# A change to a kernel

A Trainium2 kernel in Tile. Each change is traced through the code before it is run; then its result is given, and at the end why.

## The inputs

From the reference program:

~~~python
D_MODEL = 1024
BATCH = 1
SEQ = 128
DEPTH = 1
DEC_BATCH = 1
DEC_SEQ = 512
PAST_LEN = 128
GRID_W = 64
N_FOURIER_GROUPS = 4
FOURIER_GROUP_W = 128
D_FOURIER = N_FOURIER_GROUPS * FOURIER_GROUP_W
N_HEADS = 4
DK_HEAD = 128
DV_HEAD = 256
DK_TOT = N_HEADS * DK_HEAD
DV_TOT = N_HEADS * DV_HEAD
GATE_RANK = 16
GATE_TEMP = 16.0
CHUNK = 32
D_FF = 2816
N_MOD = 9
RMS_EPS = 1e-6
POS_BASE = 10000.0
IN_COLS = D_FOURIER + 2 * DK_TOT + 2 * DV_TOT + 2 * GATE_RANK + 2 * D_MODEL
kernel_name = "hybrid_fnet_gla_macaron_dit_step"
_drawn_inputs = setup_inputs
def setup_inputs(seed: int = 0) -> dict:
    key = jax.random.key(seed)
    ks = jax.random.split(key, 32)
    L, D = DEPTH, D_MODEL
    def nrm(k, shape, scale):
        return jax.random.normal(k, shape, jnp.float32) * scale
    def gain(k, shape):
        return 1.0 + 0.02 * jax.random.normal(k, shape, jnp.float32)
    st_shape = (DEC_BATCH, L, N_HEADS, DK_HEAD, DV_HEAD)
    return {
        "x_prompt": nrm(ks[0], (BATCH, SEQ, D), 1.0),
        "x_sample": nrm(ks[1], (DEC_BATCH, DEC_SEQ, D), 1.0),
        "state_gla_fwd": nrm(ks[2], st_shape, 1.0),
        "state_gla_bwd": nrm(ks[3], st_shape, 1.0),
        "c": nrm(ks[4], (DEC_BATCH, D), 1.0),
        "c_ctx": nrm(ks[5], (D,), 1.0),
        "w_ada": nrm(ks[6], (L, D, N_MOD * D), D ** -0.5),
        "b_ada": nrm(ks[7], (L, N_MOD * D), 0.02),
        "norm_ffn1": gain(ks[8], (L, D)),
        "w_ffn1_gate": nrm(ks[9], (L, D, D_FF), D ** -0.5),
        "w_ffn1_up": nrm(ks[10], (L, D, D_FF), D ** -0.5),
        "w_ffn1_down": nrm(ks[11], (L, D_FF, D), D_FF ** -0.5),
        "norm_mix": gain(ks[12], (L, D)),
        "w_in": nrm(ks[13], (L, D, IN_COLS), D ** -0.5),
        "w_alpha_fwd": nrm(ks[14], (L, GATE_RANK, DK_TOT), GATE_RANK ** -0.5),
        "b_alpha_fwd": nrm(ks[15], (L, DK_TOT), 0.1),
        "w_alpha_bwd": nrm(ks[16], (L, GATE_RANK, DK_TOT), GATE_RANK ** -0.5),
        "b_alpha_bwd": nrm(ks[17], (L, DK_TOT), 0.1),
        "gla_norm": gain(ks[18], (L, DV_TOT)),
        "w_proj_fourier": nrm(ks[19], (L, D_FOURIER, D), D_FOURIER ** -0.5),
        "w_proj_gla": nrm(ks[20], (L, DV_TOT, D), DV_TOT ** -0.5),
        "w_out": nrm(ks[21], (L, D, D), D ** -0.5),
        "norm_ffn2": gain(ks[22], (L, D)),
        "w_ffn2_gate": nrm(ks[23], (L, D, D_FF), D ** -0.5),
        "w_ffn2_up": nrm(ks[24], (L, D, D_FF), D ** -0.5),
        "w_ffn2_down": nrm(ks[25], (L, D_FF, D), D_FF ** -0.5),
        "final_norm": gain(ks[26], (D,)),
    }
def setup_inputs(seed=0):
    import zlib
    import numpy as np
    out = dict(_drawn_inputs(seed))
    spreads = {}
    factors = {'state_gla_fwd': 58.955,
     'state_gla_bwd': 49.054,
     'norm_ffn1': 6.811,
     'norm_mix': 3.625,
     'gla_norm': 34.552,
     'norm_ffn2': 20.63,
     'final_norm': 7.837,
     'b_alpha_bwd': 2.691}
    for name, (base, spread) in spreads.items():
        noise = np.random.default_rng([zlib.crc32(name.encode()), seed]).standard_normal(out[name].shape)
        drawn = base * np.exp(spread * noise) if base else spread * noise
        out[name] = __import__('jax').numpy.asarray(drawn.astype(out[name].dtype))
    for name, factor in factors.items():
        out[name] = (out[name] * factor).astype(out[name].dtype)
    return out
~~~

## The kernel

This version passes the check below.

~~~python
from contextlib import ExitStack
import concourse.bass as bass
import concourse.tile as tile
from concourse import mybir
from concourse._compat import with_exitstack
F32 = mybir.dt.float32
F32R = mybir.dt.float32r
U32 = mybir.dt.uint32
AF = mybir.ActivationFunctionType
ALU = mybir.AluOpType
P = 128
D = 1024
KD = 8
NL = 512
NC = 128
N = NL + NC
NH = N // 2
TT = N // P
DFF = 2816
H = 4
DV = 256
EPS = 1e-6
C_F, C_Q, C_K, C_V, C_R, C_A, C_G = 0, 512, 1024, 1536, 2560, 3584, 3616
NPAGES = 26
@with_exitstack
def trunk_kernel(ctx: ExitStack, tc: tile.TileContext, I, O):
    nc = tc.nc
    V, S, G, T, SP = nc.vector, nc.scalar, nc.gpsimd, nc.tensor, nc.sync
    const = ctx.enter_context(tc.tile_pool(name="const", bufs=1))
    pgs = ctx.enter_context(tc.tile_pool(name="pgs", bufs=NPAGES))
    wraw = ctx.enter_context(tc.tile_pool(name="wraw", bufs=2))
    wspl = ctx.enter_context(tc.tile_pool(name="wspl", bufs=4))
    small = ctx.enter_context(tc.tile_pool(name="small", bufs=2))
    psmm = ctx.enter_context(tc.tile_pool(name="psmm", bufs=2, space=bass.MemoryType.PSUM))
    pssc = ctx.enter_context(tc.tile_pool(name="pssc", bufs=1, space=bass.MemoryType.PSUM))
    pssm = ctx.enter_context(tc.tile_pool(name="pssm", bufs=2, space=bass.MemoryType.PSUM))
    dpool = ctx.enter_context(tc.tile_pool(name="dpool", bufs=1, space=bass.MemoryType.DRAM))
    uid = [0]
    def page(dt=F32):
        uid[0] += 1
        return pgs.tile([P, 2, N], dt, tag="pg", name=f"pg{uid[0]}")
    def mm_ps():
        uid[0] += 1
        return psmm.tile([P, 2, 512], F32, tag="mm", name=f"mm{uid[0]}")
    def sc_ps():
        uid[0] += 1
        return pssc.tile([P, 2, 512], F32, tag="sc", name=f"sc{uid[0]}")
    def sm_ps():
        uid[0] += 1
        return pssm.tile([P, 512], F32, tag="sm", name=f"sm{uid[0]}")
    def sm_tile(shape, tag, dt=F32):
        uid[0] += 1
        return small.tile(shape, dt, tag=tag, name=f"{tag}{uid[0]}")
    def load(w, r0, nk, c0, cols):
        uid[0] += 1
        raw = wraw.tile([P, 2048], F32, tag="wraw", name=f"wraw{uid[0]}")
        v = raw[:, 0:nk * cols].rearrange("p (k c) -> p k c", k=nk)
        SP.dma_start(out=v, in_=w[r0:r0 + nk * P, c0:c0 + cols].rearrange("(k p) c -> p k c", p=P))
        return v
    def split(hi, lo, src):
        S.activation(out=hi, in_=src, func=AF.Copy)
        V.tensor_tensor(out=lo, in0=src, in1=hi.bitcast(F32), op=ALU.subtract)
    def wsplit(src):
        nk, cols = src.shape[1], src.shape[2]
        uid[0] += 1
        t = wspl.tile([P, 2, 1152], F32R, tag="wspl", name=f"wspl{uid[0]}")
        hi = t[:, 0, 0:nk * cols].rearrange("p (k c) -> p k c", k=nk)
        lo = t[:, 1, 0:nk * cols].rearrange("p (k c) -> p k c", k=nk)
        split(hi, lo, src)
        return hi, lo
    def gemm_part(ps, w, acts, k, hf, nk):
        for ti, (a, b) in enumerate(((0, 0), (0, 1), (1, 0))):
            T.matmul(out=ps[:, hf, 0:NH], lhsT=w[a][:, k, :], rhs=acts[k][:, b, hf * NH:(hf + 1) * NH],
                     start=(k == 0 and ti == 0), stop=(k == nk - 1 and ti == 2))
    def gemm_w(ps, w, acts, hfs=(0, 1)):
        nk = len(acts)
        for k in range(nk):
            for ti, (a, b) in enumerate(((0, 0), (0, 1), (1, 0))):
                for hf in hfs:
                    T.matmul(out=ps[:, hf, 0:NH], lhsT=w[a][:, k, :], rhs=acts[k][:, b, hf * NH:(hf + 1) * NH],
                             start=(k == 0 and ti == 0), stop=(k == nk - 1 and ti == 2))
    def gemm_group(pss, ws, acts, by_half):
        nk = len(acts)
        for hf in range(2) if by_half else (None,):
            for k in range(nk):
                for ps, w in zip(pss, ws):
                    for h in (range(2) if hf is None else (hf,)):
                        gemm_part(ps, w, acts, k, h, nk)
    def ps_flat(ps):
        return ps[:, :, 0:NH]
    def halves(ap):
        return ap.rearrange("p (h n) -> p h n", h=2)
    SEGS = ((0, 0, 0, NH), (0, 1, NH, NL - NH), (1, 1, NL, NC))
    def ps_seg(ps, seg):
        _, hf, c0, n = seg
        o = c0 - hf * NH
        return ps[:, hf, o:o + n]
    def mm3(out, lhs, rhs, start=True, stop=True):
        T.matmul(out=out, lhsT=lhs[0], rhs=rhs[0], start=start, stop=False)
        T.matmul(out=out, lhsT=lhs[0], rhs=rhs[1], start=False, stop=False)
        T.matmul(out=out, lhsT=lhs[1], rhs=rhs[0], start=False, stop=stop)
    ident = const.tile([P, P + 1], F32, name="ident")
    SP.dma_start(out=ident, in_=I["k_id"])
    ones1 = ident[:, P:P + 1]
    ident = ident[:, 0:P]
    vec = page()
    rows = (("c", 8), ("c_ctx", 8), ("b_ada", 72), ("norm_ffn1", 8), ("norm_mix", 8), ("norm_ffn2", 8),
            ("b_alpha_fwd", 4), ("b_alpha_bwd", 4))
    vr = {}
    r = 0
    for name, n in rows:
        src = I[name]
        src = src.rearrange("a (r p) -> (a r) p", p=P) if len(src.shape) == 2 else src.rearrange("(r p) -> r p", p=P)
        SP.dma_start(out=vec[r:r + n, 0, 0:P], in_=src)
        vr[name] = r
        r += n
    ps = sm_ps()
    T.transpose(out=ps[:, 0:r], in_=vec[0:r, 0, 0:P], identity=ident[0:r, 0:r])
    vecT = const.tile([P, 128], F32, name="vecT")
    V.tensor_copy(vecT[:, 0:r], ps[:, 0:r])
    cs = const.tile([P, KD, 32], F32, name="cs")
    V.memset(cs, 0.0)
    S.activation(out=cs[:, :, 0:2].rearrange("p k r -> p r k"),
                 in_=vecT[:, 0:2 * KD].rearrange("p (r k) -> p r k", r=2), func=AF.Silu)
    negh = const.tile([P, 8], F32, name="negh")
    V.memset(negh, -0.5)
    mod = const.tile([P, 9, KD, 2], F32, name="mod")
    def ada(i, t0=0, nt=KD):
        cols = nt * P
        kp = D // cols
        ps = sm_ps()
        for k0 in range(0, KD, kp):
            raw = page().rearrange("p a n -> p (a n)")[:, 0:D].rearrange("p (k c) -> p k c", k=kp)
            SP.dma_start(out=raw, in_=I["w_ada"][k0 * P:(k0 + kp) * P, i * D + t0 * P:i * D + t0 * P + cols]
                         .rearrange("(k p) c -> p k c", p=P))
            for k in range(kp):
                wv = raw[:, k, :].rearrange("p (t j c) -> p j t c", j=4, c=32)
                for j in range(4):
                    T.matmul(out=ps[32 * j:32 * j + 32, 0:nt * 32].rearrange("p (t c) -> p t c", c=32),
                             lhsT=cs[:, k0 + k, :], rhs=wv[:, j],
                             start=(k0 + k == 0), stop=(k0 + k == KD - 1), tile_position=(0, 32 * j))
        tmp = sm_tile([P, KD * 32], "junk")
        V.transpose(out=tmp[:, 0:nt * 32], in_=ps[:, 0:nt * 32])
        c0 = vr["b_ada"] + i * KD + t0
        V.tensor_tensor(out=mod[:, i, t0:t0 + nt, :], in0=tmp[:, 0:nt * 32].rearrange("p (t c) -> p t c", c=32)[:, :, 0:2],
                        in1=vecT[:, c0:c0 + nt].unsqueeze(2).broadcast_to([P, nt, 2]), op=ALU.add)
    gsc = {}
    def make_gsc(stage, norm, t0=0, nt=KD):
        if stage not in gsc:
            gsc[stage] = const.tile([P, KD, 2], F32, name=f"gsc{stage}")
        c0 = vr[norm] + t0
        g = vecT[:, c0:c0 + nt].unsqueeze(2).broadcast_to([P, nt, 2])
        V.scalar_tensor_tensor(out=gsc[stage][:, t0:t0 + nt], in0=mod[:, 3 * stage + 1, t0:t0 + nt], scalar=1.0, in1=g,
                               op0=ALU.add, op1=ALU.mult)
    pos = page()
    posf = pos.rearrange("p a n -> p (a n)")
    SP.dma_start(out=posf[:, 0:4 * 72], in_=I["k_pos"])
    prow = posf[:, 0:32].rearrange("p (t r) -> p t r", t=4)
    pcol = posf[:, 32:32 + 256].rearrange("p (t c) -> p t c", t=4)
    xin = []
    for t in range(TT):
        pg = page()
        xt = pg.rearrange("p a n -> p (a n)")[:, 0:D]
        src = I["x_sample"][0, t * P:(t + 1) * P, :] if t < 4 else I["x_prompt"][0, :, :]
        SP.dma_start(out=xt, in_=src)
        xin.append(xt)
    xpg = [page() for _ in range(4)]
    X = [xpg[k // 2][:, k % 2, :] for k in range(KD)]
    for k in range(KD):
        ps = mm_ps()
        for t in range(TT):
            T.transpose(out=ps[:, t // 4, (t % 4) * P:(t % 4 + 1) * P], in_=xin[t][:, k * P:(k + 1) * P], identity=ident)
        lat = X[k][:, 0:NL].rearrange("p (r c) -> p r c", r=8)
        pe = (prow[:, k, :].unsqueeze(2).broadcast_to([P, 8, 64]) if k < 4
              else pcol[:, k - 4, :].unsqueeze(1).broadcast_to([P, 8, 64]))
        V.tensor_tensor(out=lat, in0=ps[:, 0, :].rearrange("p (r c) -> p r c", r=8), in1=pe, op=ALU.add)
        S.activation(out=X[k][:, NL:N], in_=ps[:, 1, 0:NC], func=AF.Copy)
    GB = 64
    NG = NH // GB
    HSEG = (((0, 0, NH),), ((0, NH, NL), (1, NL, N)))
    class Norm:
        def __init__(self, stage):
            self.stage = stage
            self.acc = page()
            self.hs = []
        def add(self, X, k, hf):
            a, b = hf * NH, (hf + 1) * NH
            if k == 0:
                S.activation(out=self.acc[:, 0, a:b], in_=X[k][:, a:b], func=AF.Square)
            else:
                sq = sm_tile([P, NH], "sqh")
                S.activation(out=sq, in_=X[k][:, a:b], func=AF.Square)
                V.tensor_tensor(out=self.acc[:, 0, a:b], in0=self.acc[:, 0, a:b], in1=sq, op=ALU.add)
        def stats(self, hf):
            a = hf * NH
            ps = sm_ps()
            for g in range(NG):
                T.matmul(out=ps[0:GB, g:g + 1], lhsT=self.acc[:, 0, a + g * GB:a + (g + 1) * GB], rhs=ones1,
                         start=True, stop=True)
            ms = sm_tile([P, 8], "ms")
            V.tensor_scalar(out=ms[0:GB, 0:NG], in0=ps[0:GB, 0:NG], scalar1=1.0 / D, scalar2=EPS,
                            op0=ALU.mult, op1=ALU.add)
            rs = sm_tile([P, 8], "rs")
            G.tensor_tensor(out=rs[0:GB, 0:NG], in0=ms[0:GB, 0:NG], in1=negh[0:GB, 0:NG], op=ALU.pow)
            rbp = page()
            rb = rbp.rearrange("p a n -> p (a n)")[0:GB, 0:NG * P].rearrange("p (g c) -> p g c", g=NG)
            V.tensor_copy(rb, rs[0:GB, 0:NG].unsqueeze(2).broadcast_to([GB, NG, P]))
            self.R = sm_ps()
            for g in range(NG):
                T.matmul(out=self.R[:, g * GB:(g + 1) * GB], lhsT=rb[:, g, :], rhs=ident[0:GB, 0:GB], start=True, stop=True)
        def apply(self, X, hf, ks=range(KD)):
            g, sh = gsc[self.stage], mod[:, 3 * self.stage]
            for k in ks:
                if len(self.hs) <= k:
                    self.hs.append(page(F32R))
                h = self.hs[k]
                t = sm_tile([P, NH], "hn")
                for r, a, b in HSEG[hf]:
                    o = a - hf * NH
                    V.scalar_tensor_tensor(out=t[:, o:o + b - a], in0=X[k][:, a:b], scalar=g[:, k, r:r + 1],
                                           in1=self.R[:, o:o + b - a], op0=ALU.mult, op1=ALU.mult)
                    S.activation(out=h[:, 0, a:b], in_=t[:, o:o + b - a], func=AF.Identity, bias=sh[:, k, r:r + 1])
                for r, a, b in HSEG[hf]:
                    o = a - hf * NH
                    V.scalar_tensor_tensor(out=h[:, 1, a:b], in0=t[:, o:o + b - a], scalar=sh[:, k, r:r + 1],
                                           in1=h[:, 0, a:b].bitcast(F32), op0=ALU.add, op1=ALU.subtract)
    def add_gated(ps, gate, X, k, hf):
        for r, a, b in HSEG[hf]:
            o = a - hf * NH
            V.scalar_tensor_tensor(out=X[k][:, a:b], in0=ps[:, hf, o:o + b - a], scalar=gate[:, k, r:r + 1],
                                   in1=X[k][:, a:b], op0=ALU.mult, op1=ALU.add)
    def halved(wd, r0, acts, gate, X, each, after):
        nk = len(acts)
        for hf in range(2):
            for mp in range(4):
                rd = load(wd, r0, nk, mp * 256, 256)
                for m in range(2):
                    k = 2 * mp + m
                    w = wsplit(rd[:, :, m * P:(m + 1) * P])
                    ps = mm_ps()
                    gemm_w(ps, w, acts, (hf,))
                    add_gated(ps, gate, X, k, hf)
                    each(k, hf)
            after(hf)
    def ffn(hs, wg, wu, wd, gate, X, by_half, each, after, fill=()):
        fill = list(fill)
        def finish(pg, pu, hid):
            g = sm_tile([P, N], "g")
            S.activation(out=halves(g), in_=ps_flat(pg), func=AF.Silu)
            t = sm_tile([P, N], "t")
            V.tensor_tensor(out=halves(t), in0=ps_flat(pu), in1=halves(g), op=ALU.mult)
            h = page(F32R)
            split(h[:, 0, :], h[:, 1, :], t)
            hid.append(h)
        for f0, nf in ((0, 8), (8, 8), (16, 6)):
            hid = []
            for fp in range(nf // 2):
                c0 = (f0 + 2 * fp) * P
                rg = load(wg, 0, KD, c0, 256)
                ru = load(wu, 0, KD, c0, 256)
                w = [wsplit(raw[:, :, f * P:(f + 1) * P]) for f in range(2) for raw in (rg, ru)]
                if f0 == 0 and fp == 0:
                    p = [mm_ps(), mm_ps(), sc_ps()]
                    gemm_group(p, w[0:3], hs, by_half)
                    finish(p[0], p[1], hid)
                    pu = mm_ps()
                    gemm_w(pu, w[3], hs)
                    finish(p[2], pu, hid)
                else:
                    for f in range(2):
                        pg = mm_ps()
                        gemm_w(pg, w[2 * f], hs)
                        pu = mm_ps()
                        gemm_w(pu, w[2 * f + 1], hs)
                        finish(pg, pu, hid)
                if fill:
                    fill.pop(0)()
            if f0 == 16:
                halved(wd, f0 * P, hid, gate, X, each, after)
                continue
            for mp in range(4):
                rd = load(wd, f0 * P, nf, mp * 256, 256)
                for m in range(2):
                    w = wsplit(rd[:, :, m * P:(m + 1) * P])
                    pd = mm_ps()
                    gemm_w(pd, w, hid)
                    for hf in range(2):
                        add_gated(pd, gate, X, 2 * mp + m, hf)
    def half_gate(i):
        t = const.tile([P, KD, 2], F32, name=f"hg{i}")
        V.tensor_scalar(out=t, in0=mod[:, i], scalar1=0.5, scalar2=None, op0=ALU.mult)
        return t
    nm = Norm(0)
    for hf in range(2):
        for k in range(KD):
            nm.add(X, k, hf)
    for q in range(2):
        ada(1, 4 * q, 4)
        ada(0, 4 * q, 4)
        make_gsc(0, "norm_ffn1", 4 * q, 4)
    nm.stats(0)
    nm1 = nm.R
    nm.stats(1)
    Rs = (nm1, nm.R)
    for k in range(KD):
        for hf in range(2):
            nm.R = Rs[hf]
            nm.apply(X, hf, (k,))
    hg = []
    def ada_fill(i):
        def f():
            ada(i)
            if i == 2:
                hg.append(half_gate(2))
            if i == 4:
                make_gsc(1, "norm_mix")
            if i == 7:
                make_gsc(2, "norm_ffn2")
            if i == 8:
                hg.append(half_gate(8))
        return f
    ada_fill(2)()
    nm2 = Norm(1)
    def after1(hf):
        nm2.stats(hf)
        nm2.apply(X, hf)
    ffn(nm.hs, I["w_ffn1_gate"], I["w_ffn1_up"], I["w_ffn1_down"], hg[0], X, False,
        lambda k, hf: nm2.add(X, k, hf), after1, [ada_fill(i) for i in (4, 3, 5, 7, 6, 8)])
    h2 = nm2.hs
    xd = dpool.tile([P, KD, N], F32, name="xd")
    for j in range(4):
        SP.dma_start(out=xd[:, 2 * j:2 * j + 2, :], in_=xpg[j])
    mk = const.tile([P, 8, P], F32, name="mk")
    SP.dma_start(out=mk, in_=I["k_msk"])
    eye = mk[:, 0, :]
    masks = mk
    w_in = I["w_in"]
    glp = page()
    glan = glp.rearrange("p a n -> p (a n)")[:, 0:D]
    SP.dma_start(out=glan, in_=I["gla_norm"][0, :].partition_broadcast(P))
    alp = page()
    alrT = alp[0:48, 0, :]
    wal = alp[0:48, 1, 0:512]
    SP.dma_start(out=wal[0:16, :], in_=I["w_alpha_fwd"])
    SP.dma_start(out=wal[32:48, :], in_=I["w_alpha_bwd"])
    def tok_weights(c0, n):
        out = []
        for k0 in (0, 4):
            hi, lo = wsplit(load(w_in, k0 * P, 4, c0, n))
            out += [(hi[:, i, :], lo[:, i, :]) for i in range(4)]
        return out
    def tok_gemm(ps_out, w, t):
        for k in range(KD):
            for ti, (a, b) in enumerate(((0, 0), (0, 1), (1, 0))):
                T.matmul(out=ps_out, lhsT=h2[k][:, a, t * P:(t + 1) * P], rhs=w[k][b],
                         start=(k == 0 and ti == 0), stop=(k == KD - 1 and ti == 2))
    def tok_page():
        return page().rearrange("p a n -> p (a n)").rearrange("p (t c) -> p t c", t=TT)
    def gate_r(dst, src, hd):
        S.activation(out=dst, in_=src, func=AF.Silu)
        V.tensor_tensor(out=dst, in0=dst, in1=glan[:, hd * DV:(hd + 1) * DV], op=ALU.mult)
    g_last = tok_page()
    alr = sm_tile([P, TT, 48], "sqh")
    V.memset(alr[:, :, 16:32], 0.0)
    w = tok_weights(C_R + (H - 1) * DV, DV + 32)
    for t in range(TT):
        ps = sm_ps()
        tok_gemm(ps[:, 0:DV + 32], w, t)
        V.tensor_copy(alr[:, t, 0:16], ps[:, DV:DV + 16])
        V.tensor_copy(alr[:, t, 32:48], ps[:, DV + 16:DV + 32])
        gate_r(g_last[:, t, :], ps[:, 0:DV], H - 1)
    ps = mm_ps()
    for t in range(TT):
        T.transpose(out=ps[0:48, t // 4, (t % 4) * P:(t % 4 + 1) * P], in_=alr[:, t, :], identity=ident)
    V.tensor_copy(alrT, ps.rearrange("p a n -> p (a n)")[0:48, 0:N])
    QS = 2.0 * float(P) ** -0.5
    oT = [page() for _ in range(4)]
    oTt = [oT[e // 2][:, e % 2, :] for e in range(8)]
    def head(hd):
        qk = page()
        for i, c0 in ((0, C_Q), (1, C_K)):
            raw = load(w_in, 0, KD, c0 + hd * P, P)
            w = wsplit(raw)
            ps = mm_ps()
            gemm_w(ps, w, h2)
            S.activation(out=halves(qk[:, i, :]), in_=ps_flat(ps), func=AF.Copy, scale=QS if i == 0 else 1.0)
        q2, kk = qk[:, 0, :], qk[:, 1, :]
        vt = tok_page()
        w = tok_weights(C_V + hd * DV, DV)
        for t in range(TT):
            ps = sm_ps()
            tok_gemm(ps[:, 0:DV], w, t)
            S.activation(out=vt[:, t, :], in_=ps[:, 0:DV], func=AF.Copy)
        gt = g_last
        if hd != H - 1:
            gt = tok_page()
            w = tok_weights(C_R + hd * DV, DV)
            for t in range(TT):
                ps = sm_ps()
                tok_gemm(ps[:, 0:DV], w, t)
                gate_r(gt[:, t, :], ps[:, 0:DV], hd)
        tot = page()
        t1 = page()
        t2 = page()
        for dr, bn in ((0, "b_alpha_fwd"), (1, "b_alpha_bwd")):
            ps = mm_ps()
            for hf in range(2):
                T.matmul(out=ps[:, hf, 0:NH], lhsT=wal[32 * dr:32 * dr + 16, hd * P:(hd + 1) * P],
                         rhs=alrT[32 * dr:32 * dr + 16, hf * NH:(hf + 1) * NH],
                         start=True, stop=True)
            bias = vecT[:, vr[bn] + hd:vr[bn] + hd + 1]
            V.tensor_scalar(out=halves(t1[:, dr, :]), in0=ps_flat(ps), scalar1=bias, scalar2=0.0, op0=ALU.add, op1=ALU.min)
            S.activation(out=halves(t2[:, dr, :]), in_=ps_flat(ps), func=AF.Abs, bias=bias)
        S.activation(out=t2, in_=t2, func=AF.Exp, scale=-1.0)
        S.activation(out=t2, in_=t2, func=AF.Ln, bias=1.0)
        V.tensor_tensor(out=t1, in0=t1, in1=t2, op=ALU.subtract)
        S.activation(out=tot, in_=t1, func=AF.Exp, scale=1.0 / 16.0)
        R = page()
        L = page()
        V.scalar_tensor_tensor(out=R[:, 0, :], in0=q2, scalar=0.5, in1=tot[:, 0, :], op0=ALU.mult, op1=ALU.mult)
        V.scalar_tensor_tensor(out=L[:, 1, :], in0=q2, scalar=0.5, in1=tot[:, 1, :], op0=ALU.mult, op1=ALU.mult)
        V.tensor_copy(R[:, 1, :], kk)
        V.tensor_copy(L[:, 0, :], kk)
        pt2 = page()
        PT = pt2[:, 0, :]
        PTc = PT.rearrange("p (c i) -> p c i", c=TT)
        sc = sc_ps()
        scf = sc.rearrange("p a n -> p (a n)")[:, 0:N]
        for c in range(TT):
            T.matmul(out=scf[:, c * P:(c + 1) * P], lhsT=kk[:, c * P:(c + 1) * P], rhs=q2[:, c * P:(c + 1) * P],
                     start=True, stop=True)
        V.tensor_tensor(out=PTc, in0=scf.rearrange("p (c i) -> p c i", c=TT),
                        in1=eye.unsqueeze(1).broadcast_to([P, TT, P]), op=ALU.mult)
        totf = [tot.rearrange("p a n -> p (a n)"), pt2[:, 1, :], t1.rearrange("p a n -> p (a n)")]
        Rf = R.rearrange("p a n -> p (a n)")
        Lf = L.rearrange("p a n -> p (a n)")
        cur = totf[0]
        comb = t2
        def side(ap, h, i):
            return ap.rearrange("p (b s i) -> p b s i", s=2, i=h)[:, :, i, :]
        for l in range(7):
            h = 1 << l
            sc = sc_ps()
            scf = sc.rearrange("p a n -> p (a n)")[:, 0:N]
            if l == 0:
                kc, qc = kk, comb[:, 1, :]
            else:
                kc, qc = comb[:, 0, :], comb[:, 1, :]
                S.activation(out=side(kc, h, 0), in_=side(L[:, 0, :], h, 0), func=AF.Copy)
                S.activation(out=side(kc, h, 1), in_=side(R[:, 1, :], h, 1), func=AF.Copy)
            S.activation(out=side(qc, h, 0), in_=side(L[:, 1, :], h, 0), func=AF.Copy)
            S.activation(out=side(qc, h, 1), in_=side(R[:, 0, :], h, 1), func=AF.Copy)
            for c in range(TT):
                T.matmul(out=scf[:, c * P:(c + 1) * P], lhsT=kc[:, c * P:(c + 1) * P], rhs=qc[:, c * P:(c + 1) * P],
                         start=True, stop=True)
            V.copy_predicated(PTc, masks[:, l + 1, :].bitcast(U32).unsqueeze(1).broadcast_to([P, TT, P]),
                              scf.rearrange("p (c i) -> p c i", c=TT))
            nb = 2 * N // (2 * h)
            rv = Rf.rearrange("p (b s i) -> p b s i", s=2, i=h)[:, :, 1, :]
            lv = Lf.rearrange("p (b s i) -> p b s i", s=2, i=h)[:, :, 0, :]
            tv = cur[:, 0:2 * nb].rearrange("p (b s) -> p b s", s=2)
            V.tensor_tensor(out=rv, in0=rv, in1=tv[:, :, 0:1].broadcast_to([P, nb, h]), op=ALU.mult)
            V.tensor_tensor(out=lv, in0=lv, in1=tv[:, :, 1:2].broadcast_to([P, nb, h]), op=ALU.mult)
            nxt = totf[1] if l % 2 == 0 else totf[2]
            V.tensor_tensor(out=nxt[:, 0:nb], in0=tv[:, :, 0], in1=tv[:, :, 1], op=ALU.mult)
            cur = nxt
        kt = page().rearrange("p a n -> p (a n)")[:, 0:8 * P].rearrange("p (s c) -> p s c", s=8)
        for dr, src, cs_ in ((0, L[:, 0, :], (0, 1, 2, 4)), (1, R[:, 1, :], (1, 2, 3, 4))):
            ps = sm_ps()
            for i, c in enumerate(cs_):
                T.transpose(out=ps[:, i * P:(i + 1) * P], in_=src[:, c * P:(c + 1) * P], identity=ident)
            S.activation(out=kt[:, dr * 4:dr * 4 + 4, :], in_=ps.rearrange("p (s c) -> p s c", s=4), func=AF.Copy)
        Sst = [None, None]
        for dr, name, order in ((0, "state_gla_fwd", (0, 1, 2)), (1, "state_gla_bwd", (3, 2, 1))):
            st = page().rearrange("p a n -> p (a n)").rearrange("p (c v) -> p c v", v=DV)
            Sst[dr] = st
            SP.dma_start(out=st[:, 0 if dr == 0 else 3, :], in_=I[name][0, 0, hd])
            for c in order:
                ps = sm_ps()
                slot = c if dr == 0 else 4 + c - 1
                T.matmul(out=ps[:, 0:DV], lhsT=kt[:, slot, :], rhs=vt[:, c, :], start=True, stop=True)
                cn = c + 1 if dr == 0 else c - 1
                V.scalar_tensor_tensor(out=st[:, cn, :], in0=st[:, c, :], scalar=cur[:, dr * TT + c:dr * TT + c + 1],
                                       in1=ps[:, 0:DV], op0=ALU.mult, op1=ALU.add)
            ps = sm_ps()
            T.matmul(out=ps[:, 0:DV], lhsT=kt[:, dr * 4 + 3, :], rhs=vt[:, 4, :], start=True, stop=True)
            S.activation(out=st[:, 4, :], in_=ps[:, 0:DV], func=AF.Copy)
            SP.dma_start(out=O[2 + dr][0, 0, hd], in_=st[:, 4, :])
        op = page().rearrange("p a n -> p (a n)").rearrange("p (t c) -> p t c", t=TT)
        ssq = sm_tile([P, 8], "ssq")
        for c in range(TT):
            ps = sm_ps()
            T.matmul(out=ps[:, 0:DV], lhsT=PTc[:, c, :], rhs=vt[:, c, :], start=True, stop=(c == 4))
            if c < 4:
                T.matmul(out=ps[:, 0:DV], lhsT=R[:, 0, c * P:(c + 1) * P], rhs=Sst[0][:, c, :], start=False, stop=False)
                T.matmul(out=ps[:, 0:DV], lhsT=L[:, 1, c * P:(c + 1) * P], rhs=Sst[1][:, c, :], start=False, stop=True)
            V.tensor_copy(op[:, c, :], ps[:, 0:DV])
            junk = sm_tile([P, DV], "junk")
            S.activation(out=junk, in_=op[:, c, :], func=AF.Square, accum_out=ssq[:, c:c + 1])
        ms = sm_tile([P, 8], "ms")
        V.tensor_scalar(out=ms[:, 0:TT], in0=ssq[:, 0:TT], scalar1=1.0 / DV, scalar2=EPS, op0=ALU.mult, op1=ALU.add)
        rs = sm_tile([P, 8], "rs")
        G.tensor_tensor(out=rs[:, 0:TT], in0=ms[:, 0:TT], in1=negh[:, 0:TT], op=ALU.pow)
        for c in range(TT):
            V.scalar_tensor_tensor(out=op[:, c, :], in0=op[:, c, :], scalar=rs[:, c:c + 1], in1=gt[:, c, :],
                                   op0=ALU.mult, op1=ALU.mult)
        for e in range(2):
            ps = sc_ps()
            psf = ps.rearrange("p a n -> p (a n)")[:, 0:N]
            for c in range(TT):
                T.transpose(out=psf[:, c * P:(c + 1) * P], in_=op[:, c, e * P:(e + 1) * P], identity=ident)
            S.activation(out=oTt[2 * hd + e], in_=psf, func=AF.Copy)
    for hd in (3, 0, 1, 2):
        head(hd)
    dft = []
    for j in range(4):
        raw = page()
        rawf = raw.rearrange("p a n -> p (a n)")[:, 0:512]
        SP.dma_start(out=rawf, in_=I["k_dft"][j * P:(j + 1) * P, :])
        t = page(F32R)
        split(t[:, 0, 0:512], t[:, 1, 0:512], rawf)
        dft.append((t[:, 0, 0:512], t[:, 1, 0:512]))
    raw = page()
    SP.dma_start(out=raw[:, 0, 0:256], in_=I["k_chn"])
    SP.dma_start(out=raw[:, 1, 0:256], in_=I["k_ctx"])
    chn = page(F32R)
    split(chn[:, 0, 0:512].rearrange("p (a n) -> p a n", a=2), chn[:, 1, 0:512].rearrange("p (a n) -> p a n", a=2),
          raw[:, :, 0:256])
    cc = [chn[:, i, 0:P] for i in range(2)]
    ss = [chn[:, i, P:2 * P] for i in range(2)]
    c1 = [chn[:, i, 2 * P:3 * P] for i in range(2)]
    s1 = [chn[:, i, 3 * P:4 * P] for i in range(2)]
    mT = []
    for g in range(4):
        raw = load(w_in, 0, KD, C_F + g * P, P)
        w = wsplit(raw)
        ps = mm_ps()
        gemm_w(ps, w, h2)
        fp = page()
        f = fp[:, 0, :]
        S.activation(out=halves(f), in_=ps_flat(ps), func=AF.Copy)
        eo = page()
        fe, fo, fn = eo[:, 0, 0:256], eo[:, 0, 256:512], eo[:, 1, 0:P]
        V.tensor_copy(fe[:, 0:1], f[:, 0:1])
        V.tensor_tensor(out=fe[:, 1:256], in0=f[:, 1:256], in1=f[:, 511:256:-1], op=ALU.add)
        V.memset(fo[:, 0:1], 0.0)
        V.tensor_tensor(out=fo[:, 1:256], in0=f[:, 1:256], in1=f[:, 511:256:-1], op=ALU.subtract)
        V.memset(fn, 0.0)
        V.tensor_copy(fn[:, 0:1], f[:, 256:257])
        V.tensor_copy(eo[:, 1, P:2 * P], f[:, NL:N])
        ehl = page(F32R)
        eol = page(F32R)
        split(ehl[:, 0, 0:512], ehl[:, 1, 0:512], eo[:, 0, 0:512])
        split(eol[:, 0, 0:256], eol[:, 1, 0:256], eo[:, 1, 0:256])
        u = sc_ps()
        uf = u.rearrange("p a n -> p (a n)")
        for j in range(2):
            mm3(uf[:, j * P:(j + 1) * P], [ehl[:, i, j * P:(j + 1) * P] for i in range(2)], cc)
            mm3(uf[:, (2 + j) * P:(3 + j) * P], [ehl[:, i, (2 + j) * P:(3 + j) * P] for i in range(2)], ss,
                stop=(j == 1))
            if j == 0:
                mm3(uf[:, 2 * P:3 * P], [eol[:, i, 0:P] for i in range(2)], cc, start=False)
        xc = [eol[:, i, P:2 * P] for i in range(2)]
        mm3(uf[:, 4 * P:5 * P], xc, cc)
        mm3(uf[:, 5 * P:6 * P], xc, ss)
        us = page(F32R)
        us2 = page(F32R)
        split(us[:, 0, 0:512], us[:, 1, 0:512], uf[:, 0:512])
        split(us2[:, 0, 0:256], us2[:, 1, 0:256], uf[:, 512:768])
        y = sc_ps()
        for j in range(4):
            mm3(y[:, 0, :], [us[:, i, j * P:(j + 1) * P] for i in range(2)], dft[j], start=(j == 0), stop=(j == 3))
        mm3(y[:, 1, 0:P], [us2[:, i, 0:P] for i in range(2)], c1, stop=False)
        mm3(y[:, 1, 0:P], [us2[:, i, P:2 * P] for i in range(2)], s1, start=False)
        m = page(F32R)
        yf = y.rearrange("p a n -> p (a n)")[:, 0:N]
        split(m[:, 0, :], m[:, 1, :], yf)
        mT.append(m)
    yap = [page() for _ in range(4)]
    ya = [yap[k // 2][:, k % 2, :] for k in range(KD)]
    for mp in range(4):
        rg = load(w_in, 0, KD, C_G + mp * 256, 256)
        rp = load(I["w_proj_fourier"], 0, 4, mp * 256, 256)
        for m in range(2):
            k = 2 * mp + m
            w = wsplit(rg[:, :, m * P:(m + 1) * P])
            ps = mm_ps()
            gemm_w(ps, w, h2)
            g = sm_tile([P, N], "g")
            S.activation(out=halves(g), in_=ps_flat(ps), func=AF.Sigmoid)
            w = wsplit(rp[:, :, m * P:(m + 1) * P])
            ps = mm_ps()
            gemm_w(ps, w, mT)
            V.tensor_tensor(out=halves(ya[k]), in0=ps_flat(ps), in1=halves(g), op=ALU.mult)
    gbp = [page() for _ in range(4)]
    gb = [gbp[k // 2][:, k % 2, :] for k in range(KD)]
    for mp in range(4):
        rg = load(w_in, 0, KD, C_G + D + mp * 256, 256)
        for m in range(2):
            w = wsplit(rg[:, :, m * P:(m + 1) * P])
            ps = mm_ps()
            gemm_w(ps, w, h2)
            S.activation(out=halves(gb[2 * mp + m]), in_=ps_flat(ps), func=AF.Sigmoid)
    ohl = []
    for e in range(8):
        t = page(F32R)
        split(t[:, 0, :], t[:, 1, :], oTt[e])
        ohl.append(t)
    yin = []
    for mp in range(4):
        rp = load(I["w_proj_gla"], 0, KD, mp * 256, 256)
        for m in range(2):
            k = 2 * mp + m
            w = wsplit(rp[:, :, m * P:(m + 1) * P])
            ps = mm_ps()
            gemm_w(ps, w, ohl)
            t = sm_tile([P, N], "t")
            V.tensor_tensor(out=halves(t), in0=ps_flat(ps), in1=halves(gb[k]), op=ALU.mult)
            V.tensor_tensor(out=t, in0=t, in1=ya[k], op=ALU.add)
            y = page(F32R)
            split(y[:, 0, :], y[:, 1, :], t)
            yin.append(y)
    xpg = [page() for _ in range(4)]
    X = [xpg[k // 2][:, k % 2, :] for k in range(KD)]
    for j in range(4):
        SP.dma_start(out=xpg[j], in_=xd[:, 2 * j:2 * j + 2, :])
    nm3 = Norm(2)
    def after2(hf):
        nm3.stats(hf)
        nm3.apply(X, hf)
    halved(I["w_out"], 0, yin, mod[:, 5], X, lambda k, hf: nm3.add(X, k, hf), after2)
    fng = page().rearrange("p a n -> p (a n)")[:, 0:D]
    SP.dma_start(out=fng, in_=I["final_norm"].partition_broadcast(P))
    groups = (((0, 128), (128, 256), (256, 320)), ((320, 384), (384, 512), (512, 640)))
    Y, fss = [], []
    for hf in range(2):
        Y.append([page().rearrange("p a n -> p (a n)")[:, 0:D] for _ in range(3)])
        fss.append(const.tile([P, 3, KD], F32, name=f"fss{hf}"))
        V.memset(fss[hf], 1.0)
    def each2(k, hf):
        ps = sm_ps()
        for i, (a, b) in enumerate(groups[hf]):
            T.transpose(out=ps[0:b - a, i * P:(i + 1) * P], in_=X[k][:, a:b], identity=ident)
        for i, (a, b) in enumerate(groups[hf]):
            n = b - a
            junk = sm_tile([P, KD * 32], "junk")
            S.activation(out=junk[0:n, 0:P], in_=ps[0:n, i * P:(i + 1) * P], func=AF.Square, accum_out=fss[hf][0:n, i, k:k + 1])
            V.tensor_tensor(out=Y[hf][i][0:n, k * P:(k + 1) * P], in0=ps[0:n, i * P:(i + 1) * P],
                            in1=fng[0:n, k * P:(k + 1) * P], op=ALU.mult)
    def after3(hf):
        ms = sm_tile([P, 8], "ms")
        V.tensor_reduce(out=ms[:, 0:3], in_=fss[hf], op=ALU.add, axis=mybir.AxisListType.X)
        V.tensor_scalar(out=ms[:, 0:3], in0=ms[:, 0:3], scalar1=1.0 / D, scalar2=EPS, op0=ALU.mult, op1=ALU.add)
        rs = sm_tile([P, 8], "rs")
        G.tensor_tensor(out=rs[:, 0:3], in0=ms[:, 0:3], in1=negh[:, 0:3], op=ALU.pow)
        for i, (a, b) in enumerate(groups[hf]):
            n = b - a
            y = Y[hf][i][0:n]
            for c0, c1, e in ((0, 640, V), (640, D, S)):
                if e is V:
                    V.tensor_scalar(out=y[:, c0:c1], in0=y[:, c0:c1], scalar1=rs[0:n, i:i + 1], scalar2=None, op0=ALU.mult)
                else:
                    S.activation(out=y[:, c0:c1], in_=y[:, c0:c1], func=AF.Copy, scale=rs[0:n, i:i + 1])
            dst = O[1][0, a:b, :] if a < NL else O[0][0, :, :]
            SP.dma_start(out=dst, in_=y)
    ffn(nm3.hs, I["w_ffn2_gate"], I["w_ffn2_up"], I["w_ffn2_down"], hg[1], X, True, each2, after3)
_INS = ["x_prompt", "x_sample", "state_gla_fwd", "state_gla_bwd", "c", "c_ctx", "w_ada", "b_ada", "norm_ffn1",
        "w_ffn1_gate", "w_ffn1_up", "w_ffn1_down", "norm_mix", "w_in", "w_alpha_fwd", "b_alpha_fwd", "w_alpha_bwd",
        "b_alpha_bwd", "gla_norm", "w_proj_fourier", "w_proj_gla", "w_out", "norm_ffn2", "w_ffn2_gate", "w_ffn2_up",
        "w_ffn2_down", "final_norm"]
_LAYERED = {"w_ada", "w_ffn1_gate", "w_ffn1_up", "w_ffn1_down", "w_in", "w_alpha_fwd", "w_alpha_bwd",
            "w_proj_fourier", "w_proj_gla", "w_out", "w_ffn2_gate", "w_ffn2_up", "w_ffn2_down"}
_OUTS = [((1, 128, 1024), "float32"), ((1, 512, 1024), "float32"),
         ((1, 1, 4, 128, 256), "float32"), ((1, 1, 4, 128, 256), "float32")]
def _shape_constants():
    import numpy as np
    j = np.arange(P)[:, None]
    i = np.arange(P)[None, :]
    kid = np.zeros((P, P + 1), np.float32)
    kid[:, 0:P] = np.eye(P)
    kid[:, P] = 1.0
    msk = np.zeros((P, 8, P), np.float32)
    msk[:, 0] = np.eye(P)
    for l in range(7):
        h = 1 << l
        msk[:, l + 1] = (i // (2 * h) == j // (2 * h)) & (i // h != j // h)
    nf = D // 4
    omega = (np.float32(10000.0) ** (-np.arange(nf, dtype=np.float32) / np.float32(nf))).astype(np.float32)
    ra = np.arange(8, dtype=np.float32)[None, :] * omega[:, None]
    ca = np.arange(64, dtype=np.float32)[None, :] * omega[:, None]
    prow = np.concatenate([np.sin(ra), np.cos(ra)], 0).astype(np.float32).reshape(4, P, 8).transpose(1, 0, 2)
    pcol = np.concatenate([np.sin(ca), np.cos(ca)], 0).astype(np.float32).reshape(4, P, 64).transpose(1, 0, 2)
    pos = np.concatenate([prow.reshape(P, -1), pcol.reshape(P, -1)], 1)
    t = np.arange(256)[:, None]
    u = np.arange(512)[None, :]
    ang = 2.0 * np.pi * ((t * u) % 512) / 512.0
    cos = np.cos(ang) / np.sqrt(512.0)
    sin = -np.sin(ang) / np.sqrt(512.0)
    sin[0] = (1.0 - 2.0 * (np.arange(512) % 2)) / np.sqrt(512.0)
    dft = np.concatenate([cos, sin], 0).astype(np.float32)
    a = 2.0 * np.pi * ((i * j) % P) / P
    chn = (np.concatenate([np.cos(a), np.sin(a)], 1) / np.sqrt(128.0)).astype(np.float32)
    cx = (np.concatenate([np.cos(a), -np.sin(a)], 1) / np.sqrt(128.0)).astype(np.float32)
    return {"k_id": kid, "k_msk": msk, "k_pos": np.ascontiguousarray(pos), "k_dft": dft, "k_chn": chn, "k_ctx": cx}
def kernel(**inputs):
    import numpy as _np
    import concourse.bacc as _bacc
    import concourse.tile as _tile
    from concourse import mybir as _mybir
    from concourse.bass_utils import run_bass_kernel_spmd as _run
    nc = _bacc.Bacc("TRN2", target_bir_lowering=False, num_devices=1)
    arrays, ins, outs = {}, {}, []
    host = {}
    for name in _INS:
        a = _np.asarray(inputs[name])
        host[name] = _np.ascontiguousarray(a[0] if name in _LAYERED else a)
    host.update(_shape_constants())
    for name, a in host.items():
        arrays[f"in_{name}_dram"] = a
        ins[name] = nc.dram_tensor(f"in_{name}_dram", a.shape, _mybir.dt.from_np(a.dtype), kind="ExternalInput").ap()
    for i, (shape, dtype) in enumerate(_OUTS):
        dt = _mybir.dt.from_np(_np.dtype(dtype))
        outs.append(nc.dram_tensor(f"out_{i}_dram", shape, dt, kind="ExternalOutput").ap())
    with _tile.TileContext(nc) as tc:
        trunk_kernel(tc, ins, outs)
    r = _run(nc, [arrays], core_ids=[0])
    return tuple(r.results[0][f"out_{i}_dram"] for i in range(len(_OUTS)))
~~~

## The check

Each version is built for the chip and then run in the instruction-level simulator with its race detector on. The run must end, and the outputs must be finite and agree with the reference within bounds. A version can fail by a data race, a semaphore race, a deadlock, NaN or inf, wrong values, a read of memory that it has not written, or a refusal by the build. The simulator fills memory that was never written with NaN and refuses most reads of bytes that still belong to an earlier tile. Tile gives a tile its slot at its first write; tiles of one tag take their slots in the order in which the code first writes them, while other ready work may be reordered; a deadlock over slots is found when the kernel is built. The race detector takes semaphore waits and drains, with what follows from them, as order. Queue order serves between TensorE's matmuls and transposes, except in the row-tile case below; on another engine it does not order a compute instruction's write after an earlier compute instruction's read, whatever the distance. It also counts as data races, when nothing orders them, two engines on one PSUM bank and 32-partition quadrant, reads included; two matmuls from different row tiles of one tiling mode into one bank and quadrant; and two Pool instructions in which different Q7 cores both read or both write the same 16 partitions, the cores being counted from each operand's start partition. A wait on an engine's compute instruction covers its earlier compute instructions. Most reads of SBUF or PSUM bytes last written under another tensor's name are refused, padding included.

## Change 1, to the kernel above

~~~diff
--- before.py
+++ after.py
@@ -359,46 +359,65 @@
     def gate_r(dst, src, hd):
         S.activation(out=dst, in_=src, func=AF.Silu)
         V.tensor_tensor(out=dst, in0=dst, in1=glan[:, hd * DV:(hd + 1) * DV], op=ALU.mult)
+    def proj_tok(w, n, each, ts):
+        for t0 in range(0, len(ts), 2):
+            ps = mm_ps()
+            for i, t in enumerate(ts[t0:t0 + 2]):
+                tok_gemm(ps[:, i, 0:n], w, t)
+                each(t, ps[:, i, 0:n])
+    def qk_weights(hd):
+        return [wsplit(load(w_in, 0, KD, c0 + hd * P, P)) for c0 in (C_Q, C_K)]
+    def qk_out(pss):
+        qk = page()
+        for i, ps in enumerate(pss):
+            S.activation(out=halves(qk[:, i, :]), in_=ps_flat(ps), func=AF.Copy, scale=QS if i == 0 else 1.0)
+        return qk
+    def proj_qk(hd):
+        pss = []
+        for w in qk_weights(hd):
+            pss.append(mm_ps())
+            gemm_w(pss[-1], w, h2)
+        return qk_out(pss)
+    def proj_v(hd):
+        vt = tok_page()
+        proj_tok(tok_weights(C_V + hd * DV, DV), DV,
+                 lambda t, ps: S.activation(out=vt[:, t, :], in_=ps, func=AF.Copy), range(TT))
+        return vt
+    def proj_r(hd):
+        gt = tok_page()
+        proj_tok(tok_weights(C_R + hd * DV, DV), DV, lambda t, ps: gate_r(gt[:, t, :], ps, hd), range(TT))
+        return gt
+    QS = 2.0 * float(P) ** -0.5
+    HL = H - 1
     g_last = tok_page()
     alr = sm_tile([P, TT, 48], "sqh")
     V.memset(alr[:, :, 16:32], 0.0)
-    w = tok_weights(C_R + (H - 1) * DV, DV + 32)
-    for t in range(TT):
-        ps = sm_ps()
-        tok_gemm(ps[:, 0:DV + 32], w, t)
+    def r_alr(t, ps):
         V.tensor_copy(alr[:, t, 0:16], ps[:, DV:DV + 16])
         V.tensor_copy(alr[:, t, 32:48], ps[:, DV + 16:DV + 32])
-        gate_r(g_last[:, t, :], ps[:, 0:DV], H - 1)
+        gate_r(g_last[:, t, :], ps[:, 0:DV], HL)
+    wqk = qk_weights(HL)
+    wr = tok_weights(C_R + HL * DV, DV + 32)
+    pss = [mm_ps(), mm_ps()]
+    for k in range(KD):
+        for ps, w in zip(pss, wqk):
+            gemm_part(ps, w, h2, k, 0, KD)
+    for t in range(2):
+        ps = sm_ps()
+        tok_gemm(ps[:, 0:DV + 32], wr, t)
+        r_alr(t, ps[:, 0:DV + 32])
+    for k in range(KD):
+        for ps, w in zip(pss, wqk):
+            gemm_part(ps, w, h2, k, 1, KD)
+    qk_first = qk_out(pss)
+    proj_tok(wr, DV + 32, r_alr, (2, 3, 4))
     ps = mm_ps()
     for t in range(TT):
         T.transpose(out=ps[0:48, t // 4, (t % 4) * P:(t % 4 + 1) * P], in_=alr[:, t, :], identity=ident)
     V.tensor_copy(alrT, ps.rearrange("p a n -> p (a n)")[0:48, 0:N])
-    QS = 2.0 * float(P) ** -0.5
-    oT = [page() for _ in range(4)]
-    oTt = [oT[e // 2][:, e % 2, :] for e in range(8)]
-    def head(hd):
-        qk = page()
-        for i, c0 in ((0, C_Q), (1, C_K)):
-            raw = load(w_in, 0, KD, c0 + hd * P, P)
-            w = wsplit(raw)
-            ps = mm_ps()
-            gemm_w(ps, w, h2)
-            S.activation(out=halves(qk[:, i, :]), in_=ps_flat(ps), func=AF.Copy, scale=QS if i == 0 else 1.0)
+    oTt = [None] * 8
+    def head(hd, qk):
         q2, kk = qk[:, 0, :], qk[:, 1, :]
-        vt = tok_page()
-        w = tok_weights(C_V + hd * DV, DV)
-        for t in range(TT):
-            ps = sm_ps()
-            tok_gemm(ps[:, 0:DV], w, t)
-            S.activation(out=vt[:, t, :], in_=ps[:, 0:DV], func=AF.Copy)
-        gt = g_last
-        if hd != H - 1:
-            gt = tok_page()
-            w = tok_weights(C_R + hd * DV, DV)
-            for t in range(TT):
-                ps = sm_ps()
-                tok_gemm(ps[:, 0:DV], w, t)
-                gate_r(gt[:, t, :], ps[:, 0:DV], hd)
         tot = page()
         t1 = page()
         t2 = page()
@@ -464,6 +483,8 @@
             nxt = totf[1] if l % 2 == 0 else totf[2]
             V.tensor_tensor(out=nxt[:, 0:nb], in0=tv[:, :, 0], in1=tv[:, :, 1], op=ALU.mult)
             cur = nxt
+        vt = proj_v(hd)
+        gt = g_last if hd == HL else proj_r(hd)
         kt = page().rearrange("p a n -> p (a n)")[:, 0:8 * P].rearrange("p (s c) -> p s c", s=8)
         for dr, src, cs_ in ((0, L[:, 0, :], (0, 1, 2, 4)), (1, R[:, 1, :], (1, 2, 3, 4))):
             ps = sm_ps()
@@ -504,14 +525,29 @@
         for c in range(TT):
             V.scalar_tensor_tensor(out=op[:, c, :], in0=op[:, c, :], scalar=rs[:, c:c + 1], in1=gt[:, c, :],
                                    op0=ALU.mult, op1=ALU.mult)
+        op2 = page()
+        oTt[2 * hd], oTt[2 * hd + 1] = op2[:, 0, :], op2[:, 1, :]
         for e in range(2):
             ps = sc_ps()
             psf = ps.rearrange("p a n -> p (a n)")[:, 0:N]
             for c in range(TT):
                 T.transpose(out=psf[:, c * P:(c + 1) * P], in_=op[:, c, e * P:(e + 1) * P], identity=ident)
             S.activation(out=oTt[2 * hd + e], in_=psf, func=AF.Copy)
-    for hd in (3, 0, 1, 2):
-        head(hd)
+    qk = qk_first
+    for hd in (HL, 0, 1, 2):
+        head(hd, qk)
+        if hd != 2:
+            qk = proj_qk((hd + 1) % H)
+    gbd = dpool.tile([P, KD, N], F32, name="gbd")
+    for mp in range(4):
+        rg = load(w_in, 0, KD, C_G + D + mp * 256, 256)
+        for m in range(2):
+            w = wsplit(rg[:, :, m * P:(m + 1) * P])
+            ps = mm_ps()
+            gemm_w(ps, w, h2)
+            g = sm_tile([P, N], "g")
+            S.activation(out=halves(g), in_=ps_flat(ps), func=AF.Sigmoid)
+            SP.dma_start(out=gbd[:, 2 * mp + m, :], in_=g)
     dft = []
     for j in range(4):
         raw = page()
@@ -592,15 +628,6 @@
             ps = mm_ps()
             gemm_w(ps, w, mT)
             V.tensor_tensor(out=halves(ya[k]), in0=ps_flat(ps), in1=halves(g), op=ALU.mult)
-    gbp = [page() for _ in range(4)]
-    gb = [gbp[k // 2][:, k % 2, :] for k in range(KD)]
-    for mp in range(4):
-        rg = load(w_in, 0, KD, C_G + D + mp * 256, 256)
-        for m in range(2):
-            w = wsplit(rg[:, :, m * P:(m + 1) * P])
-            ps = mm_ps()
-            gemm_w(ps, w, h2)
-            S.activation(out=halves(gb[2 * mp + m]), in_=ps_flat(ps), func=AF.Sigmoid)
     ohl = []
     for e in range(8):
         t = page(F32R)
@@ -614,8 +641,10 @@
             w = wsplit(rp[:, :, m * P:(m + 1) * P])
             ps = mm_ps()
             gemm_w(ps, w, ohl)
+            g = sm_tile([P, N], "g")
+            SP.dma_start(out=g, in_=gbd[:, k, :])
             t = sm_tile([P, N], "t")
-            V.tensor_tensor(out=halves(t), in0=ps_flat(ps), in1=halves(gb[k]), op=ALU.mult)
+            V.tensor_tensor(out=halves(t), in0=ps_flat(ps), in1=halves(g), op=ALU.mult)
             V.tensor_tensor(out=t, in0=t, in1=ya[k], op=ALU.add)
             y = page(F32R)
             split(y[:, 0, :], y[:, 1, :], t)
~~~

### Trace

1. Hunks in order.
 - Hunk 1a adds `proj_tok` (tag "mm", one bank per token block), `qk_weights`, `qk_out`, `proj_qk`, `proj_v` and `proj_r`.
 - Hunk 1b moves `QS` up and starts head 3's q/k projection by halves with `gemm_part`. It is interleaved with token blocks 0 and 1 of the gate/alpha projection in tag "sm"; blocks 2 to 4 use tag "mm".
 - Hunk 1c replaces the four `oT` pages by `oTt = [None] * 8`, and drops q/k, v and r from the start of `head`.
 - Hunk 2 places `proj_v` and `proj_r` after the seven levels.
 - Hunk 3 adds page `op2` per head, chains `proj_qk`, and adds a DRAM tile `gbd` written from "g" tiles.
 - Hunks 4 and 5 remove `gbp` and reload each gate from `gbd` into a "g" tile.

2. `proj_tok` indices. `ts = range(5)` gives slices (0,1), (2,3), (4); `(2, 3, 4)` gives (2,3), (4). Block i writes `ps[:, i, 0:n]`, n = 256 or 288 fp32, that is 1024 or 1152 bytes of a 2048-byte bank. Does the second block's `start` destroy the first block's sum? The Trainium skill's PSUM page says the clear covers the one bank of the output, and i = 0 and i = 1 are different banks of `[P, 2, 512]`. In addition group 0 has ended before group 1 starts. For block 4 only half 0 is written, and `each` reads only half 0. Sums and reads are intact.

3. Split accumulation in hunk 1b. `gemm_part(ps, w, h2, k, 0, KD)` starts at k=0, ti=0 and stops at k=7, ti=2 in bank 0 of each of two tiles. The later loop does the same for hf=1 in bank 1. Between them, `tok_gemm` writes an "sm" bank. Four different banks hold the q/k groups, so none clears another. `qk_out` reads `ps_flat(ps)` after both halves. `h2` at half 0 covers columns 0..319, and token blocks 0 and 1 need 0..255.

4. PSUM slots. Tag "mm" has two slots: `pss` holds both. The two "sm" tiles come next, and the next "mm" tile is first written in `proj_tok(wr, ...)`, after `qk_out` in the code. Could "sm" block? At that point the last `self.R` of `nm2` has readers only in `nm2.apply`, which precedes and needs no "sm" tile. The wait can be met. `proj_qk` takes one "mm" tile per weight and holds two until `qk_out`; no third is requested in between.

5. Weight slots. "wspl" has four: `wqk` takes two, `tok_weights(..., DV + 32)` takes two. Its width is 4 * 288 = 1152, the exact row of the tile. All four are live together; is a fifth written before one is released? The next `wsplit` is `proj_v`'s inside `head`, after the `wqk` and `wr` matmuls in the code. "wraw" tiles are released by their splits, so two slots suffice.

6. Alpha path. `alr[:, :, 16:32]` is zeroed; columns 0:16 and 32:48 are written for t = 0, 1 by the explicit loop and t = 2, 3, 4 by `proj_tok`. All five blocks exist before the transposes read them. `gate_r` fills `g_last[:, t, :]` for the same five, with gain columns of `HL` = 3. The vector copies and the scalar Silu read one bank of one tile, a pair Tile serializes.

7. Head arguments. The order is (3, 0, 1, 2). After 3, `(3 + 1) % 4` = 0; after 0, 1; after 1, 2; after 2 none. Each `qk` matches the next head. i = 0 takes `C_Q` with `QS`, i = 1 takes `C_K`; `QS` is bound before the first `qk_out` call. `vt` and `gt` are first read in the state updates, output matmuls and final scaling, all after their new place.

8. Page slots, worst head, hd = 2. During the levels: h2 8, `glp` and `alp` 2, three `op2`, `qk` 1, then `tot`, `t1`, `t2`, `R`, `L`, `pt2` 6, total 20 of 26. After l = 6, `cur` is `totf[1]`, which lies in `pt2`; `qk`, `tot`, `t1` and `t2` have had their last reads. That leaves 16; adding `vt`, `gt`, `kt`, two `st`, `op`, `op2` gives 23. Even where `vt` or `gt` takes a slot before those releases, the releases depend only on level work written earlier. For the first head: 8 + 2 + `g_last` + `qk` + 6 = 18. The remaining `xpg` pages are released by the `xd` stores. No circular wait appears.

9. `oTt`. Head 3 fills entries 6 and 7, heads 0, 1, 2 fill 0 to 5. `S.activation(out=oTt[2 * hd + e], ...)` writes both halves, 640 columns each. Is any `None` left when `ohl` reads? All eight entries are replaced by then.

10. `gbd` tag. `dpool` has `bufs=1` and `xd` is live until X is reloaded. The only explicit key is `name`. In the code, `half_gate` makes two simultaneously live tiles of one local variable `t` in the one-buffer `const` pool, distinguished only by `name=f"hg{i}"`; `fss0` and `fss1` likewise coexist. So the name separates tags, and `xd` and `gbd` do not share one.

11. `gbd` data. Stores cover 2*mp+m = 0..7, each `[P, 640]`; loads use `k = 2 * mp + m`. The DMA page warns that two DMAs on one queue are not ordered, so a completion wait is needed. Both ends use the same DRAM tile, whose accesses Tile tracks; the store also holds its "g" slot until complete. Both tiles are F32 and plain copies suit SP.

12. "g" and "t" reuse. In the output loop `g` is loaded, then multiplied with PSUM into `t`: one PSUM input and one SBUF input. Two "g" slots rotate through the gbd loop, the fourier gates and the reloads; every reader precedes the third allocation. The small pool gains no tag.

13. Later pages. In the DFT part: h2 8, four `op2`, `dft` 4, `chn` 1, `mT` up to 3 = 20; `fp`, `eo`, `ehl`, `eol`, `us`, `us2` reach 26, and `m` follows the release of `fp` and `eo`, whose readers are earlier. removed

14. Weighing. Arithmetic is the same with the same operand order. The riskiest new access is the `gbd` round trip beside a live `xd`; Tile's dependency tracking on that tile closes it. No fault is met in the traced lines, so the forecast is that the version runs and agrees with the reference.

Verdict before the run: it passes the check (chance of passing: 90 in 100).

### Result

The version passed the check.

## Why change 1 passed

A near version deadlocked:

~~~text
DeadlockException: Deadlock detected!
Tile pg826_8272 (needed by I-8275, InstActivation from kernel.py::61) is waiting for a slot of tag 'pg' of pool 'pgs' (bufs=26); all of that tag's slots are held by pg413_4525, pg415_4530, pg417_4535, pg419_4540, pg421_4545, pg423_4550, pg425_4555, pg427_4560, pg540_5501, pg609_6124, pg678_6747, pg747_7370, pg750_7385, pg751_7386, pg752_7387, pg753_7388, pg775_7823, pg777_7828, pg779_7833, pg781_7838, pg783_7844, pg795_7964, pg807_8084, pg819_8204, pg824_8263, pg825_8271.
[cut]
~~~

From that version to this one:

~~~diff
--- before.py
+++ after.py
@@ -539,6 +539,5 @@
         if hd != 2:
             qk = proj_qk((hd + 1) % H)
-    gbp = [page() for _ in range(4)]
-    gb = [gbp[k // 2][:, k % 2, :] for k in range(KD)]
+    gbd = dpool.tile([P, KD, N], F32, name="gbd")
     for mp in range(4):
         rg = load(w_in, 0, KD, C_G + D + mp * 256, 256)
@@ -547,5 +546,7 @@
             ps = mm_ps()
             gemm_w(ps, w, h2)
-            S.activation(out=halves(gb[2 * mp + m]), in_=ps_flat(ps), func=AF.Sigmoid)
+            g = sm_tile([P, N], "g")
+            S.activation(out=halves(g), in_=ps_flat(ps), func=AF.Sigmoid)
+            SP.dma_start(out=gbd[:, 2 * mp + m, :], in_=g)
     dft = []
     for j in range(4):
@@ -641,6 +642,8 @@
             ps = mm_ps()
             gemm_w(ps, w, ohl)
+            g = sm_tile([P, N], "g")
+            SP.dma_start(out=g, in_=gbd[:, k, :])
             t = sm_tile([P, N], "t")
-            V.tensor_tensor(out=halves(t), in0=ps_flat(ps), in1=halves(gb[k]), op=ALU.mult)
+            V.tensor_tensor(out=halves(t), in0=ps_flat(ps), in1=halves(g), op=ALU.mult)
             V.tensor_tensor(out=t, in0=t, in1=ya[k], op=ALU.add)
             y = page(F32R)
~~~

The tight place is page tag `pg`, with `NPAGES = 26`, in the fourth pass of the Fourier loop. There `h2` holds 8, the per-head `op2` pages 4, `dft` 4, `chn` 1 and the earlier `mT` pages 3, which is 20. `eo`, `ehl` and `eol` bring it to 23.

The near version also kept four `gbp` pages from before this loop until the GLA projection: 24. Its list fits in full: eight pages pg413 to pg427, pg540/609/678/747, gates pg750 to pg753, pg775 to pg783 for `dft` and `chn`, pg795/807/819 for `mT`, then pg824 (`eo`) and pg825 (`ehl`). By the order of `uid`, pg826 is `eol`. Its first write, the activation in `split`, needs a slot, but `eo` is that split's source, `ehl` waits for the `u` matmuls interleaved with those of `eol`, and the gates wait for the later `ohl` product.

The rule comes from the message and the stated slot behaviour: a tile's first write cannot wait on slots whose last readers depend on that write or on work behind it. `gbd = dpool.tile(...)` moves the gates to DRAM, with only a short-lived `g` on chip at each end. Tile tracks the store and load on `gbd`.

The trace in hindsight. The forecast was right. Step 13 decided it: its 20 long-lived pages (8 + 4 + 4 + 1 + 3) and its bound of 26 with all six temporaries recount correctly, though it did not compute what four gate pages held across the loop would do. Step 8's totals of 20, 16 and 23 also recount. Steps 11 and 12 relied on tracked dependencies for the `gbd` round trip; the pass settles that for the build and the simulator. A chip run is not run.

To carry over. When long-lived tiles are produced earlier than before, add them to the count at every later peak of the same tag up to their last read, and check whether the first write that meets a full pool must precede the reads that free its slots.
